# A change to a kernel

A Trainium2 kernel in Tile for eight cores. Each change is traced through the code before it is run; then its result is given, and at the end why.

## The inputs

From the reference program:

~~~python
D_MODEL = 2048
BATCH = 1
SEQ = 256
DEPTH = 1
MLSTM_HEADS = 4
MLSTM_QK_DIM = 256
MLSTM_V_DIM = 512
MLSTM_QK_WIDTH = MLSTM_HEADS * MLSTM_QK_DIM
MLSTM_WIDTH = MLSTM_HEADS * MLSTM_V_DIM
CHUNK = 64
N_GATE_COLS = 4 * MLSTM_HEADS
LRU_WIDTH = D_MODEL
LRU_BLOCKS = 16
LRU_BLOCK_DIM = LRU_WIDTH // LRU_BLOCKS
LRU_C = 8.0
CONV_W = 4
CONV_LEFT = 2
N_DIR = 2
NORM_EPS = 1e-6
N_IN = 2 * MLSTM_QK_WIDTH + 3 * MLSTM_WIDTH + N_GATE_COLS + 2 * LRU_WIDTH + 2 * D_MODEL
kernel_name = "hybrid_mlstm_rglru_gated_parallel_encoder"
_drawn_inputs = setup_float32
def setup_float32(seed: int = 0) -> dict:
    key = jax.random.key(0)
    ks = jax.random.split(key, 16)
    f32 = jnp.float32
    nrm = lambda k, shape, scale: jax.random.normal(k, shape, f32) * scale
    x = jax.random.normal(ks[0], (BATCH, SEQ, D_MODEL), f32)
    norm_g = 1.0 + nrm(ks[1], (DEPTH, D_MODEL), 0.02)
    w_in = nrm(ks[2], (DEPTH, D_MODEL, N_IN), D_MODEL ** -0.5)
    i_bias = nrm(ks[3], (DEPTH, 2 * MLSTM_HEADS), 0.1)
    f_bias = 3.0 + 3.0 * jax.random.uniform(ks[4], (DEPTH, 2 * MLSTM_HEADS), f32)
    b_if = jnp.concatenate([i_bias, f_bias], axis=-1)
    head_g = 1.0 + nrm(ks[5], (DEPTH, MLSTM_WIDTH), 0.02)
    conv_w = nrm(ks[6], (DEPTH, CONV_W, LRU_WIDTH), CONV_W ** -0.5)
    conv_b = nrm(ks[7], (DEPTH, LRU_WIDTH), 0.02)
    w_rg = nrm(ks[8], (DEPTH, N_DIR, 2, LRU_BLOCKS, LRU_BLOCK_DIM, LRU_BLOCK_DIM), LRU_BLOCK_DIM ** -0.5)
    b_rg = nrm(ks[9], (DEPTH, N_DIR, 2, LRU_WIDTH), 0.02)
    u = jax.random.uniform(ks[10], (DEPTH, N_DIR, LRU_WIDTH), f32, 0.9, 0.999)
    lru_lambda = jnp.log(u) - jnp.log1p(-u)
    w_branch_a = nrm(ks[11], (DEPTH, MLSTM_WIDTH, D_MODEL), MLSTM_WIDTH ** -0.5)
    w_branch_b = nrm(ks[12], (DEPTH, LRU_WIDTH, D_MODEL), LRU_WIDTH ** -0.5)
    w_out = nrm(ks[13], (DEPTH, D_MODEL, D_MODEL), D_MODEL ** -0.5)
    final_g = 1.0 + nrm(ks[14], (D_MODEL,), 0.02)
    return {"x": x, "norm_g": norm_g, "w_in": w_in, "b_if": b_if, "head_g": head_g,
            "conv_w": conv_w, "conv_b": conv_b, "w_rg": w_rg, "b_rg": b_rg,
            "lru_lambda": lru_lambda, "w_branch_a": w_branch_a, "w_branch_b": w_branch_b,
            "w_out": w_out, "final_g": final_g}
def setup_float32(seed=0):
    import zlib
    import numpy as np
    out = dict(_drawn_inputs(seed))
    spreads = {}
    factors = {'norm_g': 4.261, 'head_g': 8.0, 'b_rg': 8.0, 'final_g': 2.783}
    for name, (base, spread) in spreads.items():
        noise = np.random.default_rng([zlib.crc32(name.encode()), seed]).standard_normal(out[name].shape)
        drawn = base * np.exp(spread * noise) if base else spread * noise
        out[name] = __import__('jax').numpy.asarray(drawn.astype(out[name].dtype))
    for name, factor in factors.items():
        out[name] = (out[name] * factor).astype(out[name].dtype)
    return out
def setup_inputs():
    return {k: jnp.asarray(v).astype(jnp.bfloat16) for k, v in setup_float32(0).items()}
~~~

## The kernel

This version passes the check below.

~~~python
import concourse.bass as bass
from concourse import mybir
from concourse.kernels.custom_comms.operand import DstId, remote_transfer
from concourse.libnrt import (
    PhysicalAddress,
    get_dma_mask_from_physical,
    logical_to_physical_core_id,
)
GROUPS = [list(range(8))]
RANK = ("core_a", "core_b", "hbm")
BF = mybir.dt.bfloat16
F32 = mybir.dt.float32
F32R = mybir.dt.float32r
ALU = mybir.AluOpType
ACT = mybir.ActivationFunctionType
P = 128
EPS = 1e-6
NEG = -1e30
DEPTH = 3
def input_shard_spec():
    return {
        "head_g": (None, RANK),
        "conv_w": (None, None, RANK),
        "conv_b": (None, RANK),
        "w_rg": (None, None, None, RANK, None, None),
        "b_rg": (None, None, None, RANK),
        "lru_lambda": (None, None, RANK),
        "w_branch_a": (None, None, RANK),
        "w_branch_b": (None, None, RANK),
        "w_out": (None, None, RANK),
        "final_g": (RANK,),
    }
def _phys(arm):
    return [
        logical_to_physical_core_id(q, arm.node_id_4 & 1, trn_type="TRN2")
        for q in range(128)
    ]
def _to(arm, rank, mask, sem, src, dst):
    lg = arm.logical % 128
    pd = _phys(arm)[lg - lg % 8 + rank]
    reach = get_dma_mask_from_physical(arm.pa.phys, pd)
    mask = mask & reach
    assert mask, (lg, rank)
    pa = PhysicalAddress.from_phys(pd)
    return remote_transfer(
        dst_ids=[DstId(rid=pa.rid, pnc=pa.pnc)],
        dma_engine_mask=mask,
        remote_sem=sem.sem,
        src=src,
        dst=dst,
    )
def _engines_to0(arm):
    ph = _phys(arm)
    base = arm.logical % 128 - arm.logical % 8
    return sum(bin(get_dma_mask_from_physical(ph[base + q], ph[base])).count("1") for q in range(8))
def kernel(tc, ins, outs):
    nc = tc.nc
    out = outs[0]
    POOL = mybir.EngineType.Pool
    with (
        tc.sbuf_pool(name="sb", bufs=1) as sb,
        tc.sbuf_pool(name="wp", bufs=1) as wp,
        tc.psum_pool(name="pj", bufs=3) as pj,
        tc.psum_pool(name="tp", bufs=2) as tp,
        tc.psum_pool(name="ms", bufs=3) as ms,
    ):
        def T(shape, dt, name):
            return sb.tile(shape, dt, name=name)
        qk = T([P, 2, 2, 256], F32R, "qk")
        ssr = T([P, 2], F32, "ssr")
        Ya = T([P, 8, 512], BF, "Ya")
        Yb = T([P, 8, 512], BF, "Yb")
        Mg = [T([P, 8, 2, P], BF, "Mg0"), T([P, 8, P], BF, "Mg1"), T([P, 8, P], BF, "Mg2")]
        Rt = [T([P, 8, 256], BF, f"Rt{t}") for t in range(2)]
        Rs = [T([P, 8, t + 1], F32, f"Rs{t}") for t in range(2)]
        for t in range(2):
            nc.vector.memset(Rt[t][:], 0.0)
            nc.vector.memset(Rs[t][:], 0.0)
        with tc.collective(
            replica_groups=GROUPS,
            shared_outs=[t[:] for t in [qk, ssr, Ya, Yb] + Mg + Rt + Rs],
            sems=11,
        ) as cc, tc.manual_schedule():
            _body(tc, nc, ins, out, cc, T, wp, pj, tp, ms, qk, ssr, Ya, Yb, Mg, Rt, Rs, POOL)
def _body(tc, nc, ins, out, cc, T, wp, pj, tp, ms, qk, ssr, Ya, Yb, Mg, Rt, Rs, POOL):
    early = tc.sbuf_pool(name="early", bufs=1)
    eb = early.__enter__()
    def E(shape, dt, name):
        return eb.tile(shape, dt, name=name)
    V, S, G, PE = nc.vector, nc.scalar, nc.gpsimd, nc.tensor
    AX = mybir.AxisListType
    sems = cc.sems
    x = ins["x"][0].rearrange("(t p) d -> p t d", p=P)
    win = ins["w_in"][0].rearrange("(k p) n -> p k n", p=P)
    xt = E([P, 2, 2048], BF, "xt")
    def xload(c):
        nc.sync.dma_start(out=xt[:, :, c * 512:(c + 1) * 512], in_=x[:, :, c * 512:(c + 1) * 512])
    for c in range(4):
        xload(c)
    pid = nc.sync.partition_id()
    wt_ = E([P, P], BF, "wt_")
    V.memset(wt_[:], 1.0)
    pidv = nc.vector.partition_id()
    pidg = nc.gpsimd.partition_id()
    wps = pj.tile([P, P], F32, name="p")
    def warmup(n):
        for _ in range(n):
            PE.matmul(wps[:], lhsT=wt_[:], rhs=wt_[:], start=True, stop=True)
    ng = E([16, P], BF, "ng")
    vr = T([24, P], BF, "vr")
    r2 = lambda ap: ap.rearrange("(b p) -> b p", p=P)
    nc.scalar.dma_start(out=ng[:], in_=ins["norm_g"][0].rearrange("(k p) -> k p", p=P))
    nc.scalar.dma_start(out=vr[20:24], in_=ins["lru_lambda"][0].rearrange("d (b p) -> (d b) p", p=P))
    nc.scalar.dma_start(out=vr[2:10], in_=ins["conv_w"][0].rearrange("t (b p) -> (t b) p", p=P))
    loads = []
    def load(dst, src, after=None):
        i = nc.sync.dma_start(out=dst, in_=src)
        for dep in ([loads[-DEPTH if len(loads) > 5 else -DEPTH - 1]] if len(loads) >= DEPTH + 1 else []) + ([after] if after else []):
            tc.add_manual_dep(
                i.ins, dep.ins.name,
                mybir.DependencyInfo(mybir.DependencyClass.Sync, mybir.DependencyReason.DATA),
                reason="bounded number of loads in flight, behind exchanges that are due")
        loads.append(i)
        return i
    wsl = [wp.tile([P, 16, 256], BF, name=f"w{i}") for i in range(6)]
    def whalf(slot, view, h, after=None):
        load(wsl[slot][:, h * 8:h * 8 + 8], view[:, h * 8:h * 8 + 8], after)
    def wload(slot, view, after=None):
        whalf(slot, view, 0, after)
        whalf(slot, view, 1)
        return wsl[slot]
    def cols(base):
        return win[:, :, bass.ds(pid * 256 + base, 256)]
    def rows(name):
        return ins[name][0].rearrange("(k p) n -> p k n", p=P)
    wxb = wsl[1]
    for q in range(4):
        load(wxb[:, q * 4:q * 4 + 4], cols(8208)[:, q * 4:q * 4 + 4])
    wv = wload(0, cols(2048))
    wqk = wload(2, win[:, :, bass.ds((pid % 2) * 1024 + (pid // 2) * 256, 256)])
    wg = T([P, 16, 16], BF, "wg")
    load(wg[:], win[:, :, 8192:8208])
    wrg = T([P, 2, 2, 2, P], BF, "wrg")
    for d in range(2):
        load(wrg[:, d], ins["w_rg"][0, d].rearrange("g b c e -> c g b e"))
    wzb = wload(3, cols(10256))
    wo = wload(4, cols(4096))
    idb = T([P, P], BF, "idb")
    idf = T([P, P], F32, "idf")
    zf = T([P, P], F32, "zf")
    ones_b = T([P, P], BF, "ones_b")
    up = T([P, P], BF, "up")
    lo = T([P, P], BF, "lo")
    mkF = T([P, 256], F32, "mkF")
    mkB = T([P, 256], F32, "mkB")
    quart = T([P, 1], F32, "quart")
    mhalf = T([P, 2], F32, "mhalf")
    warm = T([P, 1], F32, "warm")
    G.memset(ones_b[:], 1.0)
    G.memset(quart[:], 0.25 + 2.0 ** -25)
    G.memset(mhalf[:], -0.5)
    S.activation(warm[:], quart[:], ACT.Softplus)
    G.affine_select(out=idb[:], in_=ones_b[:], pattern=[[-1, P]], compare_op=ALU.is_equal,
                    fill=0.0, base=0, channel_multiplier=1)
    G.dma_start(out=vr[10:12], in_=r2(ins["conv_b"][0]))
    G.dma_start(out=vr[12:20], in_=ins["b_rg"][0].rearrange("d g (b p) -> (d g b) p", p=P))
    G.dma_start(out=vr[0:2], in_=r2(ins["head_g"][0]))
    bif = T([P, 16], BF, "bif")
    G.dma_start(out=bif[:], in_=ins["b_if"][0].partition_broadcast(P))
    fg = T([P, 256], BF, "fg")
    G.dma_start(out=fg[:], in_=ins["final_g"][:].partition_broadcast(P))
    G.tensor_copy(idf[:], idb[:])
    id2 = T([P, P], BF, "id2")
    G.tensor_tensor(out=id2[:], in0=idb[:], in1=idb[:], op=ALU.add)
    G.affine_select(out=up[:], in_=ones_b[:], pattern=[[1, P]], compare_op=ALU.is_ge,
                    fill=0.0, base=0, channel_multiplier=-1)
    G.affine_select(out=lo[:], in_=ones_b[:], pattern=[[-1, P]], compare_op=ALU.is_ge,
                    fill=0.0, base=0, channel_multiplier=1)
    xpad = T([P, 2, 260], F32, "xpad")
    G.memset(xpad[:], 0.0)
    warmup(20)
    gp = ms.tile([P, 64], BF, name="m")
    PE.transpose(gp[:, 0:16], ng[:], idb[:16, :16])
    gcol = T([P, 16], F32, "gcol")
    V.tensor_copy(gcol[:], gp[:, 0:16])
    hT = T([P, 16, 256], BF, "hT")
    hR = E([P, 16, 256], F32R, "hR")
    sq = T([P, 2, 2], F32, "sq")
    junk = [E([P, 1024], BF, f"junk{i}") for i in range(2)]
    pts = [tp.tile([P, 4, 256], BF, name="t") if i < 2 else ms.tile([P, 4, 256], BF, name="m") for i in range(4)]
    def transposes(k4):
        for kk in range(4):
            c = (k4 * 4 + kk) * P
            for t in range(2):
                PE.transpose(pts[k4][:, kk, t * P:(t + 1) * P], xt[:, t, c:c + P], idb[:])
    def evacs(dst, k4, k0=0, k1=4):
        for kk in range(k0, k1):
            k = k4 * 4 + kk
            if k4 % 2:
                S.activation(dst[:, k, :], pts[k4][:, kk, :], ACT.Copy, scale=gcol[:, k:k + 1])
            else:
                V.tensor_scalar(dst[:, k, :], pts[k4][:, kk, :], gcol[:, k:k + 1], None, op0=ALU.mult)
    def sumsq_s(t, h):
        S.activation(junk[0][:], xt[:, t, h * 1024:(h + 1) * 1024], ACT.Square, accum_out=sq[:, h, t:t + 1])
    def sumsq_v(t, h):
        xv = xt[:, t, h * 1024:(h + 1) * 1024]
        V.scalar_tensor_tensor(out=junk[1][:], in0=xv, scalar=1.0, in1=xv,
                               op0=ALU.mult, op1=ALU.mult, accum_out=sq[:, h, t:t + 1])
    pxb = [pj.tile([P, 256], F32, name="p") for _ in range(2)]
    def xbmm(k0, k1):
        for c in range(2):
            for k in range(k0, k1):
                PE.matmul(pxb[c][:], lhsT=wxb[:, k, c * P:(c + 1) * P], rhs=hT[:, k, :],
                          start=(k == 0), stop=(k == 15))
    for k4 in range(4):
        transposes(k4)
    warmup(8)
    evacs(hT, 0)
    evacs(hT, 1)
    sumsq_v(1, 0)
    evacs(hT, 2)
    evacs(hT, 3)
    sumsq_s(0, 0)
    for q in range(4):
        xbmm(q * 4, q * 4 + 4)
        if q == 2:
            PE.transpose(gp[:, 32:56], vr[:], idb[:24, :24])
    sumsq_v(1, 1)
    sumsq_v(0, 1)
    rst = T([P, 2], F32, "rst")
    V.tensor_tensor(out=rst[:], in0=sq[:, 0], in1=sq[:, 1], op=ALU.add)
    V.tensor_scalar(rst[:], rst[:], 1.0 / 2048, EPS, op0=ALU.mult, op1=ALU.add)
    vec = T([P, 24], F32, "vec")
    V.tensor_copy(vec[:], gp[:, 32:56])
    lam = vec[:, 20:24]
    brh = T([P, 8], F32, "brh")
    V.tensor_scalar(brh[:], vec[:, 12:20], 0.5, None, op0=ALU.mult)
    hg4 = T([P, 2], F32, "hg4")
    V.tensor_scalar(hg4[:], vec[:, 0:2], 0.25, None, op0=ALU.mult)
    le = T([P, 4], F32, "le")
    S.activation(le[:], lam, ACT.Softplus, scale=-1.0)
    rstd = T([P, 2], F32, "rstd")
    G.tensor_tensor(out=rstd[:], in0=rst[:], in1=mhalf[:], op=ALU.pow)
    G.memset(zf[:], 0.0)
    G.memset(mkF[:], 0.0)
    G.memset(mkB[:], 0.0)
    G.affine_select(out=mkF[:, P:], in_=zf[:], pattern=[[-1, P]], compare_op=ALU.is_ge,
                    fill=NEG, base=0, channel_multiplier=1)
    G.affine_select(out=mkB[:, :P], in_=zf[:], pattern=[[1, P]], compare_op=ALU.is_ge,
                    fill=NEG, base=0, channel_multiplier=-1)
    class Proj:
        def __init__(self, w, rhs=hT):
            self.ps = pj.tile([P, 2, 256], F32, name="p")
            self.w, self.rhs = w, rhs
        def mm(self, c, k0=0, k1=16):
            for k in range(k0, k1):
                PE.matmul(self.ps[:, c, :], lhsT=self.w[:, k, c * P:(c + 1) * P], rhs=self.rhs[:, k, :],
                          start=(k == 0), stop=(k == 15))
    rp = ms.tile([P, 256], F32, name="m")
    for t in range(2):
        PE.transpose(rp[:, t * P:(t + 1) * P], rstd[:, t:t + 1].to_broadcast([P, P]), idf[:])
    evacs(hR, 1)
    evacs(hR, 3)
    rrow = T([P, 256], F32, "rrow")
    V.tensor_copy(rrow[:], rp[:])
    rrow2 = rrow[:].unsqueeze(1).to_broadcast([P, 2, 256])
    for b in range(2):
        V.tensor_tensor(out=xpad[:, b, 2:258], in0=pxb[b][:], in1=rrow[:], op=ALU.mult)
    vg = [pj.tile([P, 256], F32, name="p") for _ in range(2)]
    for kh in range(2):
        for t in range(2):
            for k in range(kh * 8, kh * 8 + 8):
                PE.matmul(vg[t][:], lhsT=hT[:, k, t * P:(t + 1) * P], rhs=wv[:, k, :],
                          start=(k == 0), stop=(k == 15))
    xc = T([P, 2, 256], BF, "xc")
    acc = [T([P, 2, 256], F32, f"acc{i}") for i in range(2)]
    cw = lambda t, b: vec[:, 2 + 2 * t + b:3 + 2 * t + b]
    for b in range(2):
        S.activation(acc[0][:, b], xpad[:, b, 0:256], ACT.Identity, scale=cw(0, b),
                     bias=vec[:, 10 + b:11 + b])
    evacs(hR, 0)
    evacs(hR, 2)
    hc = T([P, 4], F32, "hc")
    V.tensor_scalar(hc[:], le[:], -4.0, None, op0=ALU.mult)
    for b in range(2):
        V.scalar_tensor_tensor(out=acc[1][:, b], in0=xpad[:, b, 1:257], scalar=cw(1, b),
                               in1=acc[0][:, b], op0=ALU.mult, op1=ALU.add)
    for b in range(2):
        V.scalar_tensor_tensor(out=acc[0][:, b], in0=xpad[:, b, 2:258], scalar=cw(2, b),
                               in1=acc[1][:, b], op0=ALU.mult, op1=ALU.add)
    for b in range(2):
        V.scalar_tensor_tensor(out=xc[:, b], in0=xpad[:, b, 3:259], scalar=cw(3, b),
                               in1=acc[0][:, b], op0=ALU.mult, op1=ALU.add)
    xo = T([P, 2, 256], BF, "xo")
    G.tensor_copy(xo[:], xt[:, :, bass.ds(pidg * 256, 256)])
    wR = E([P, 16, 256], F32R, "wR")
    G.tensor_copy(wR[:, 0:4, :], wqk[:, 0:4, :])
    S.copy(wR[:, 4:8, :], wqk[:, 4:8, :])
    G.tensor_copy(wR[:, 8:12, :], wqk[:, 8:12, :])
    S.copy(wR[:, 12:16, :], wqk[:, 12:16, :])
    vb = [T([P, 256], BF, f"vb{t}") for t in range(2)]
    for t in range(2):
        S.activation(vb[t][:], vg[t][:, 0:256], ACT.Copy, scale=rstd[:, t:t + 1])
    pqk = Proj(wR, hR)
    pqk.mm(0)
    pg = ms.tile([P, 2, 16], F32, name="m")
    for t in range(2):
        for k in range(16):
            PE.matmul(pg[:, t, :], lhsT=hT[:, k, t * P:(t + 1) * P], rhs=wg[:, k, :],
                      start=(k == 0), stop=(k == 15))
    gt = T([P, 2, 4], F32, "gt")
    hsel = bass.ds(pidv // 2, 4, step=4)
    gr = [T([P, 16], F32, f"gr{t}") for t in range(2)]
    for t in range(2):
        V.scalar_tensor_tensor(out=gr[t][:], in0=pg[:, t, :], scalar=rstd[:, t:t + 1], in1=bif[:],
                               op0=ALU.mult, op1=ALU.add)
    for t in range(2):
        V.tensor_copy(gt[:, t, :], gr[t][:, hsel])
    ig, fgt = gt[:, :, 0:2], gt[:, :, 2:4]
    fe = T([P, 2, 2], F32, "fe")
    S.activation(fe[:], fgt, ACT.Softplus, scale=-1.0)
    lfs = T([P, 3, 2, 2], BF, "lfs")
    lr = T([P, 2, 2], F32, "lr")
    V.tensor_copy(lfs[:, 0], fe[:])
    V.tensor_tensor(out=lr[:], in0=fe[:], in1=lfs[:, 0], op=ALU.subtract)
    V.tensor_copy(lfs[:, 1], lr[:])
    V.tensor_tensor(out=lfs[:, 2], in0=lr[:], in1=lfs[:, 1], op=ALU.subtract)
    th = T([P, 2, 2, 512], F32, "th")
    a = T([P, 2, 512], F32, "a")
    def gates(g):
        for d in range(2):
            gp2 = ms.tile([P, 2, 256], F32, name="m")
            for b in range(2):
                PE.matmul(gp2[:, b, :], lhsT=wrg[:, d, g, b, :], rhs=xc[:, b, :], start=True, stop=True)
            for b in range(2):
                S.activation(th[:, d, g, b * 256:(b + 1) * 256], gp2[:, b, :], ACT.Tanh,
                             scale=0.5, bias=brh[:, d * 4 + g * 2 + b:d * 4 + g * 2 + b + 1])
    gates(0)
    for d in range(2):
        for b in range(2):
            sl = slice(b * 256, (b + 1) * 256)
            h_ = hc[:, d * 2 + b:d * 2 + b + 1]
            S.activation(a[:, d, sl], th[:, d, 0, sl], ACT.Exp, scale=h_, bias=h_)
    pqk.mm(1)
    bp = ms.tile([P, 2, 2, 3], F32, name="m")
    part = lambda t, d: lfs[:, :, t, d]
    PE.matmul(bp[:, 0, 0, :], lhsT=up[:], rhs=part(0, 0), start=True, stop=True)
    PE.matmul(bp[:, 1, 0, :], lhsT=up[:], rhs=part(1, 0), start=True, stop=False)
    PE.matmul(bp[:, 1, 0, :], lhsT=ones_b[:], rhs=part(0, 0), start=False, stop=True)
    PE.matmul(bp[:, 1, 1, :], lhsT=lo[:], rhs=part(1, 1), start=True, stop=True)
    PE.matmul(bp[:, 0, 1, :], lhsT=lo[:], rhs=part(0, 1), start=True, stop=False)
    PE.matmul(bp[:, 0, 1, :], lhsT=ones_b[:], rhs=part(1, 1), start=False, stop=True)
    bc = T([P, 2, 2], F32, "bc")
    V.tensor_reduce(out=bc[:], in_=bp[:], axis=AX.X, op=ALU.add)
    ac = T([P, 2, 2], F32, "ac")
    V.tensor_tensor(out=ac[:], in0=ig, in1=bc[:], op=ALU.add)
    mqk = T([P, 2, 256], F32R, "mqk")
    imqk = V.tensor_tensor(out=mqk[:], in0=pqk.ps[:], in1=rrow2, op=ALU.mult)
    early.__exit__(None, None, None)
    late = tc.sbuf_pool(name="late", bufs=1)
    lb = late.__enter__()
    def L(shape, dt, name):
        return lb.tile(shape, dt, name=name)
    for arm in tc.SwitchCoreId([POOL], n=256):
        r = arm.logical % 8
        cc.remote_dma_fused([
            _to(arm, r, 0x00FF, sems[0], mqk[:], qk[:, r & 1]),
            _to(arm, r ^ 1, 0xFF00, sems[0], mqk[:], qk[:, r & 1]),
        ])
    cc.wait_inc(sems[0], 16, acquire=[qk[:]])
    wz = wload(5, cols(6144), after=imqk)
    wga = wload(1, cols(12304))
    wgb = wload(0, cols(14352))
    wbb = wsl[2]
    whalf(2, rows("w_branch_b"), 0)
    def evac(ps, name):
        e = L([P, 2, 256], BF, name)
        V.tensor_tensor(out=e[:], in0=ps[:], in1=rrow2, op=ALU.mult)
        return e
    def tanh_half(e, name):
        t_ = L([P, 2, 256], BF, name)
        S.activation(t_[:], e[:], ACT.Tanh, scale=0.5)
        return t_
    fl = lambda t_: t_[:].rearrange("p c s -> p (c s)")
    pzb = Proj(wzb)
    pzb.mm(0, 0, 6)
    ap_ = ms.tile([P, 2, 256], F32, name="m")
    for d in range(2):
        for t in range(2):
            PE.transpose(ap_[:, d, t * P:(t + 1) * P],
                         ac[:, t, d:d + 1].to_broadcast([P, P]), idf[:])
    pzb.mm(0, 6, 16)
    am = T([P, 4, 256], F32, "am")
    wt = gm = am
    mrow = T([P, 4], F32, "mrow")
    nm = T([P, 4], F32, "nm")
    den = T([P, 4], F32, "den")
    blocks = [
        (0, 0, 0, slice(0, P), mkF[:, P:]),
        (1, 0, 1, slice(0, 256), mkF[:]),
        (2, 1, 0, slice(0, 256), mkB[:]),
        (3, 1, 1, slice(P, 256), mkB[:, :P]),
    ]
    for i, d, j, r, mk in blocks:
        V.tensor_tensor(out=am[:, i, r], in0=ap_[:, d, r], in1=mk, op=ALU.add)
    for i, d, j, r, mk in blocks:
        V.tensor_reduce(out=mrow[:, i:i + 1], in_=am[:, i, r], axis=AX.X, op=ALU.max)
    V.tensor_scalar(mrow[:], mrow[:], 0.0, None, op0=ALU.max)
    V.tensor_scalar(nm[:], mrow[:], -1.0, None, op0=ALU.mult)
    bd = bc[:].rearrange("p t d -> p d t")
    em = T([P, 4], F32, "em")
    V.tensor_tensor(out=em[:].rearrange("p (d t) -> p d t", d=2),
                    in0=bd, in1=mrow[:].rearrange("p (d t) -> p d t", d=2), op=ALU.subtract)
    for i, d, j, r, mk in blocks:
        S.activation(wt[:, i, r], am[:, i, r], ACT.Exp, bias=nm[:, i:i + 1])
    S.activation(em[:], em[:], ACT.Exp)
    a2 = T([P, 2, 512], F32, "a2")
    for d in range(2):
        V.scalar_tensor_tensor(out=a2[:, d], in0=a[:, d], scalar=1.0, in1=a[:, d],
                               op0=ALU.min, op1=ALU.mult)
    gates(1)
    sp = ms.tile([P, 2, 256], F32, name="m")
    for j in range(2):
        for dt in range(2):
            PE.matmul(sp[:, j, :], lhsT=qk[:, 0, dt, j * P:(j + 1) * P], rhs=qk[:, 1, dt, :],
                      start=(dt == 0), stop=(dt == 1))
    pzb.mm(1)
    po = Proj(wo)
    po.mm(0)
    for i, d, j, r, mk in blocks:
        V.scalar_tensor_tensor(out=gm[:, i, r], in0=sp[:, j, r], scalar=1.0 / 16, in1=wt[:, i, r],
                               op0=ALU.mult, op1=ALU.mult, accum_out=den[:, i:i + 1])
    V.scalar_tensor_tensor(out=nm[:], in0=den[:], scalar=-1.0, in1=den[:], op0=ALU.mult, op1=ALU.max)
    V.tensor_tensor(out=nm[:], in0=nm[:], in1=em[:], op=ALU.max)
    rd = T([P, 4], F32, "rd")
    V.reciprocal(rd[:], nm[:])
    pm = L([P, 2, 256], BF, "pm")
    V.tensor_scalar(pm[:, 0, :], gm[:, 2, :], rd[:, 2:3], None, op0=ALU.mult)
    V.tensor_scalar(pm[:, 1, :], gm[:, 1, :], rd[:, 1:2], None, op0=ALU.mult)
    V.scalar_tensor_tensor(out=pm[:, 0, :P], in0=gm[:, 0, :P], scalar=rd[:, 0:1], in1=pm[:, 0, :P],
                           op0=ALU.mult, op1=ALU.add)
    V.scalar_tensor_tensor(out=pm[:, 1, P:], in0=gm[:, 3, P:], scalar=rd[:, 3:4], in1=pm[:, 1, P:],
                           op0=ALU.mult, op1=ALU.add)
    zb = evac(pzb.ps, "zb")
    u = T([P, 2, 512], F32, "u")
    xcf = xc[:].rearrange("p b s -> p (b s)")
    ptp = tp.tile([P, 2, 256], BF, name="t")
    for s in range(2):
        for j in range(2):
            PE.transpose(ptp[:, s, j * P:(j + 1) * P], pm[:, j, s * P:(s + 1) * P], idb[:])
    pT = L([P, 2, 256], BF, "pT")
    S.copy(pT[:], ptp[:])
    tzb = tanh_half(zb, "tzb")
    S.activation(a2[:, 0], a2[:, 0], ACT.Sqrt, bias=quart[:], scale=-0.25)
    for d in range(2):
        V.scalar_tensor_tensor(out=u[:, d], in0=th[:, d, 1], scalar=1.0, in1=xcf, op0=ALU.add, op1=ALU.mult)
    gzb = L([P, 512], BF, "gzb")
    V.scalar_tensor_tensor(out=gzb[:], in0=fl(tzb), scalar=1.0, in1=fl(zb), op0=ALU.add, op1=ALU.mult)
    po.mm(1)
    hp = ms.tile([P, 2, 256], F32, name="m")
    for c in range(2):
        for s in range(2):
            PE.matmul(hp[:, c, :], lhsT=vb[s][:, c * P:(c + 1) * P], rhs=pT[:, s, :],
                      start=(s == 0), stop=(s == 1))
    hsq = L([P, 2, 256], BF, "hsq")
    S.activation(hsq[:], hp[:], ACT.Square)
    S.activation(a2[:, 1], a2[:, 1], ACT.Sqrt, bias=quart[:], scale=-0.25)
    o = evac(po.ps, "o")
    to = tanh_half(o, "to")
    pz = Proj(wz)
    pz.mm(0)
    sp2 = ms.tile([P, 2], F32, name="m")
    for j in range(2):
        for c in range(2):
            PE.matmul(sp2[:, j:j + 1], lhsT=hsq[:, c, j * P:(j + 1) * P], rhs=ones_b[:, 0:1],
                      start=(c == 0), stop=(c == 1))
    hl = T([P, 2, 512], F32, "hl")
    def scan(d):
        V.tensor_tensor(out=u[:, d], in0=u[:, d], in1=a2[:, d], op=ALU.mult)
        for b in range(2):
            sl = slice(b * 256, (b + 1) * 256)
            rev = slice(None, None, -1 if d else 1)
            V.tensor_tensor_scan(out=hl[:, d, sl][:, rev], data0=a[:, d, sl][:, rev],
                                 data1=u[:, d, sl][:, rev], initial=0.0, op0=ALU.mult, op1=ALU.add)
    scan(0)
    ssl = T([P, 2], F32, "ssl")
    issl = V.tensor_copy(ssl[:], sp2[:])
    for arm in tc.SwitchCoreId([POOL], n=256):
        r = arm.logical % 8
        cc.remote_dma_fused([_to(arm, r ^ 1, 0xFFFF, sems[1], ssl[:], ssr[:])])
    cc.wait_inc(sems[1], 16, acquire=[ssr[:]])
    whalf(2, rows("w_branch_b"), 1, after=issl)
    pz.mm(1)
    scan(1)
    hn = T([P, 2], F32, "hn")
    V.tensor_tensor(out=hn[:], in0=ssl[:], in1=ssr[:], op=ALU.add)
    V.tensor_scalar(hn[:], hn[:], 1.0 / 512, EPS, op0=ALU.mult, op1=ALU.add)
    hr = T([P, 2], F32, "hr")
    G.tensor_tensor(out=hr[:], in0=hn[:], in1=mhalf[:], op=ALU.pow)
    hb = T([P, 512], F32, "hb")
    V.tensor_tensor(out=hb[:], in0=hl[:, 0], in1=hl[:, 1], op=ALU.add)
    yb = L([P, 512], BF, "yb")
    iyb = V.scalar_tensor_tensor(out=yb[:], in0=hb[:], scalar=0.5, in1=gzb[:], op0=ALU.mult, op1=ALU.mult)
    inc = cc.remote_dma_broadcast_einops(Yb[:], yb[:], remote_sem=sems[2], repeat="R p f -> S p R f")
    cc.wait_inc(sems[2], inc, acquire=[Yb[:]])
    wba = wload(3, rows("w_branch_a"))
    z = evac(pz.ps, "z")
    tz = tanh_half(z, "tz")
    pga = Proj(wga)
    pga.mm(0)
    hrp = ms.tile([P, 256], F32, name="m")
    for t in range(2):
        PE.transpose(hrp[:, t * P:(t + 1) * P], hr[:, t:t + 1].to_broadcast([P, P]), idf[:])
    pga.mm(1)
    hrr = L([P, 256], F32, "hrr")
    S.copy(hrr[:], hrp[:])
    gz = L([P, 512], F32, "gz")
    V.scalar_tensor_tensor(out=gz[:], in0=fl(tz), scalar=1.0, in1=fl(z), op0=ALU.add, op1=ALU.mult)
    V.scalar_tensor_tensor(out=gz[:], in0=fl(to), scalar=1.0, in1=gz[:], op0=ALU.add, op1=ALU.mult)
    hs = L([P, 2, 256], F32, "hs")
    ya = L([P, 512], BF, "ya")
    for c in range(2):
        V.scalar_tensor_tensor(out=hs[:, c], in0=hp[:, c], scalar=hg4[:, c:c + 1], in1=hrr[:],
                               op0=ALU.mult, op1=ALU.mult)
    iya = V.tensor_tensor(out=ya[:], in0=fl(hs), in1=gz[:], op=ALU.mult)
    inc = cc.remote_dma_broadcast_einops(Ya[:], ya[:], remote_sem=sems[3], repeat="R p f -> S p R f")
    cc.wait_inc(sems[3], inc, acquire=[Ya[:]])
    pgb = Proj(wgb)
    pgb.mm(0)
    pgb.mm(1)
    ga = evac(pga.ps, "ga")
    tga = tanh_half(ga, "tga")
    gb = evac(pgb.ps, "gb")
    tgb = tanh_half(gb, "tgb")
    wout = wload(4, rows("w_out"), after=iya)
    warm2 = T([P, 1], F32, "warm2")
    S.activation(warm2[:], quart[:], ACT.Sqrt)
    epsc = T([P, 1], F32, "epsc")
    G.memset(epsc[:], EPS)
    def branch(ps, w, Y, c, t):
        for k in range(16):
            PE.matmul(ps, lhsT=w[:, k, c * P:(c + 1) * P],
                      rhs=Y[:, k // 2, (k % 2) * 256 + t * P:(k % 2) * 256 + (t + 1) * P],
                      start=(k == 0), stop=(k == 15))
    def gated(dst, g, ps):
        V.scalar_tensor_tensor(out=dst, in0=g, scalar=1.0, in1=ps, op0=ALU.add, op1=ALU.mult)
    def merged(i, t, cs, m2, psa):
        m1 = L([P, len(cs), P], F32, f"m1{i}")
        gated(m1[:], tga[:, cs[0]:cs[-1] + 1, t * P:(t + 1) * P], psa)
        m = L([P, len(cs) * P], BF, f"mm{i}")
        V.tensor_tensor(out=m[:].rearrange("p (c s) -> p c s", s=P), in0=m1[:], in1=m2, op=ALU.add)
        if len(cs) == 2:
            dst, src, pat = Mg[i][:].rearrange("p r c s -> p r (c s)"), m[:], "R p f -> S p R f"
        else:
            dst, src, pat = Mg[i][:], m[:], "R p f -> S p R f"
        inc = cc.remote_dma_broadcast_einops(dst, src, remote_sem=sems[4 + i], repeat=pat)
        cc.wait_inc(sems[4 + i], inc, acquire=[Mg[i][:]])
    m2 = [L([P, 2, P], F32, f"m2{t}") for t in range(2)]
    for t in range(2):
        psb = pj.tile([P, 2, P], F32, name="p")
        for c in range(2):
            branch(psb[:, c, :], wbb, Yb, c, t)
        gated(m2[t][:], tgb[:, :, t * P:(t + 1) * P], psb[:])
        if t == 0:
            psa = pj.tile([P, 2, P], F32, name="p")
            for c in range(2):
                branch(psa[:, c, :], wba, Ya, c, t)
            merged(0, 0, [0, 1], m2[0][:], psa[:])
        else:
            for c in range(2):
                psa = pj.tile([P, 1, P], F32, name="p")
                branch(psa[:, 0, :], wba, Ya, c, t)
                merged(1 + c, 1, [c], m2[1][:, c:c + 1, :], psa[:])
    op0 = pj.tile([P, 256], F32, name="p")
    op1 = [tp.tile([P, P], F32, name="t") for _ in range(2)]
    PE.matmul(op0[:], lhsT=id2[:], rhs=xo[:, 0, :], start=True, stop=False)
    for c in range(2):
        for r in range(8):
            PE.matmul(op0[:], lhsT=Mg[0][:, r, c, :], rhs=wout[:, r * 2 + c, :],
                      start=False, stop=(c == 1 and r == 7))
    for h in range(2):
        PE.matmul(op1[h][:], lhsT=id2[:], rhs=xo[:, 1, h * P:(h + 1) * P], start=True, stop=False)
    for c in range(2):
        for h in range(2):
            for r in range(8):
                PE.matmul(op1[h][:], lhsT=Mg[1 + c][:, r, :], rhs=wout[:, r * 2 + c, h * P:(h + 1) * P],
                          start=False, stop=(c == 1 and r == 7))
    yss = [T([P, n], F32, f"yss{n}") for n in (1, 2)]
    sd = [L([P, 256], BF, "sd0"), L([P, P], BF, "sd1"), L([P, P], BF, "sd2")]
    fo = [L([P, 8, 256], BF, f"fo{t}") for t in range(2)]
    fs = T([P, 2], F32, "fs")
    fr = T([P, 2], F32, "fr")
    def scaled(i, ps, f0, f1):
        V.scalar_tensor_tensor(out=sd[i][:], in0=ps, scalar=0.5, in1=fg[:, f0:f1], op0=ALU.mult, op1=ALU.mult)
    def square(dst, i, ps):
        jk = L([P, ps.shape[-1]], BF, f"jk{i}")
        S.activation(jk[:], ps, ACT.Square, scale=0.5, accum_out=dst)
    def to0(arm, i, src, dst):
        cc.remote_dma_fused([_to(arm, 0, 0xFFFF, sems[i], src, dst)])
    def arrived(arm, i, dst):
        cc.wait_inc(sems[i], _engines_to0(arm), acquire=[dst])
    of = out[0].rearrange("(t p) (r f) -> t p r f", p=P, f=256)
    def rms(t, src):
        V.tensor_reduce(out=fs[:, t:t + 1], in_=src, axis=AX.XY, op=ALU.add)
        S.activation(fs[:, t:t + 1], fs[:, t:t + 1], ACT.Sqrt, scale=1.0 / 2048, bias=epsc[:])
        V.reciprocal(fr[:, t:t + 1], fs[:, t:t + 1])
    def store(t, rs):
        V.tensor_scalar(fo[t][:, rs], Rt[t][:, rs], fr[:, t:t + 1], None, op0=ALU.mult)
        nc.sync.dma_start(out=of[t][:, rs], in_=fo[t][:, rs])
    square(yss[0][:], 0, op0[:])
    scaled(0, op0[:], 0, 256)
    for arm in tc.SwitchCoreId([POOL], n=256):
        r = arm.logical % 8
        to0(arm, 7, yss[0][:], Rs[0][:, r])
        to0(arm, 8, sd[0][:], Rt[0][:, r])
        if r == 0:
            arrived(arm, 7, Rs[0][:])
            arrived(arm, 8, Rt[0][:])
    rms(0, Rs[0][:])
    scaled(1, op1[0][:], 0, P)
    square(yss[1][:, 0:1], 1, op1[0][:])
    store(0, slice(0, 4))
    square(yss[1][:, 1:2], 2, op1[1][:])
    scaled(2, op1[1][:], P, 256)
    for arm in tc.SwitchCoreId([POOL], n=256):
        r = arm.logical % 8
        to0(arm, 9, sd[1][:], Rt[1][:, r, 0:P])
        to0(arm, 10, yss[1][:], Rs[1][:, r])
        to0(arm, 9, sd[2][:], Rt[1][:, r, P:256])
        if r == 0:
            arrived(arm, 10, Rs[1][:])
            arrived(arm, 9, Rt[1][:])
            arrived(arm, 9, Rt[1][:])
    store(0, slice(4, 8))
    rms(1, Rs[1][:])
    for rr in range(4):
        store(1, slice(rr * 2, rr * 2 + 2))
    late.__exit__(None, None, None)
~~~

## The check

Each version is built for the chip and then run in the instruction-level simulator with its race detector on. The run must end, and the outputs must be finite and agree with the reference within bounds. A version can fail by a data race, a semaphore race, a deadlock, NaN or inf, wrong values, a read of memory that it has not written, or a refusal by the build. The simulator fills memory that was never written with NaN and refuses most reads of bytes that still belong to an earlier tile. Tile gives a tile its slot at its first write; tiles of one tag take their slots in the order in which the code first writes them, while other ready work may be reordered; a deadlock over slots is found when the kernel is built.

## Change 1, to the kernel above

~~~diff
--- before.py
+++ after.py
@@ -73,9 +73,6 @@
         Mg = [T([P, 8, 2, P], BF, "Mg0"), T([P, 8, P], BF, "Mg1"), T([P, 8, P], BF, "Mg2")]
         Rt = [T([P, 8, 256], BF, f"Rt{t}") for t in range(2)]
         Rs = [T([P, 8, t + 1], F32, f"Rs{t}") for t in range(2)]
-        for t in range(2):
-            nc.vector.memset(Rt[t][:], 0.0)
-            nc.vector.memset(Rs[t][:], 0.0)
         with tc.collective(
             replica_groups=GROUPS,
             shared_outs=[t[:] for t in [qk, ssr, Ya, Yb] + Mg + Rt + Rs],
~~~

### Trace

1. Inventory. The diff has one hunk, in `kernel`. It drops the two-trip loop with `nc.vector.memset(Rt[t][:], 0.0)` and `nc.vector.memset(Rs[t][:], 0.0)`, four Vector writes in all. The tiles touched are Rt0 and Rt1, each [128, 8, 256] BF (4096 bytes per partition), Rs0 [128, 8, 1] F32 (32 bytes) and Rs1 [128, 8, 2] F32 (64 bytes). No semaphore, pool, tag, shape or PSUM bank changes.

2. Do the tiles still exist when they are shared? They are still created by `T(...)` and listed in `shared_outs=[t[:] for t in [qk, ssr, Ya, Yb] + Mg + Rt + Rs]`. `qk`, `ssr`, `Ya`, `Yb` and `Mg` stand in the same list with no local write before it, so being unwritten at that point is already an accepted form for a shared tile. Each of the four has its own name in `sb`, so none shares a slot, and the total space is unchanged.

3. Did a wait go away with the block? The memsets carried only the dependency from Vector to the opening of the collective. No explicit semaphore is tied to them. Removing a local write cannot add a conflict with an incoming remote write; it removes one possible pair.

4. Who writes Rs0 now? The only write is `to0(arm, 7, yss[0][:], Rs[0][:, r])`. Inside it, `_to(arm, 0, 0xFFFF, ...)` names rank 0 as destination whatever the sender. For r = 0, core 0 fills its own column 0; for r = 3, core 3 fills column 3 on core 0; for r = 7, column 7 on core 0. Core 0 thus has all 8 columns written, and cores 1 to 7 have none.

5. Who writes Rt0? `to0(arm, 8, sd[0][:], Rt[0][:, r])` fills rows r = 0..7 of 256 columns, again only on core 0. For Rt1, semaphore 9 carries `Rt[1][:, r, 0:P]` and `Rt[1][:, r, P:256]`, which together cover 256 columns per r. Rs1 gets `Rs[1][:, r]`, two values per r. All of these land on core 0, so full coverage holds there.

6. Are the reads on core 0 ordered? `if r == 0:` runs `arrived(arm, 7, Rs[0][:])` and `arrived(arm, 8, Rt[0][:])`, each waiting for `_engines_to0(arm)`, the sum of engine bits over eight senders. The second exchange waits once on 10 and twice on 9, matching two transfers per sender on 9. Core 0 therefore reads `Rs` and `Rt` only after arrival, and its values do not depend on the zeros. This closes core 0.

7. Do cores 1 to 7 skip the reads? The switch closes after the `if r == 0` block. `rms(0, Rs[0][:])` stands outside it, at the indentation of `_body`, so every core runs it. On core 1 its first instruction, `V.tensor_reduce(out=fs[:, t:t + 1], in_=src, axis=AX.XY, op=ALU.add)`, takes all 8 words of Rs0 per partition. Nothing has written those words on core 1: the memset is gone, and step 4 shows no transfer to that rank. The read is of never-written SBUF.

8. Could another line supply these bytes on core 1? `Rs` occurs in `shared_outs`, in the `to0` destinations, in the `arrived` acquires under r == 0 and in `rms`. An acquire writes no data, and it does not run on core 1 anyway. The suspicion stands.

9. What follows on core 1? The fill is NaN, so `fs` becomes NaN; `ACT.Sqrt`, with its bias of EPS, and `V.reciprocal` carry it into `fr`. `store(0, slice(0, 4))` then multiplies unwritten Rt0 rows 0..3 by `fr` and sends them to `of`. The same happens with `rms(1, ...)` and the four `store(1, ...)` trips. With the memsets, those cores computed 0 times 1/sqrt(1e-6), which is finite.

10. Weighing. No new race, wait cycle or space problem appears. On seven of eight cores the `tensor_reduce` of Rs0 meets unwritten memory on every schedule, ahead of any output. The NaN in the arithmetic and in those cores' outputs is a consequence of that read, so it ranks second as a label. The forecast is a failure at the read of never-written memory.

Verdict before the run: it reads memory that it has not written, or goes out of bounds (chance of passing: 5 in 100).

### Result

The version read memory that it had not written, or went out of bounds.

~~~text
concourse.bass_interp.WorkerFailure: Worker process crashed during simulation: 3 (exit code 1), 4 (exit code 1), 5 (exit code 1), 6 (exit code 1), 7 (exit code 1), 8 (exit code 1)
Worker 3 raised RuntimeError: Attempt to read data for sbuf tensor Rs0_118 (id: 15) accessed memory that's uninitialized
(The other workers' errors are in this exception's `raised`, and on stderr.)
~~~

## Why change 1 failed

Another version passed the same check. Against the failing version:

~~~diff
--- before.py
+++ after.py
@@ -365,6 +365,9 @@
             _to(arm, r ^ 1, 0xFF00, sems[0], mqk[:], qk[:, r & 1]),
         ])
     cc.wait_inc(sems[0], 16, acquire=[qk[:]])
+    for t in range(2):
+        G.memset(Rt[t][:], 0.0)
+        G.memset(Rs[t][:], 0.0)
     wz = wload(5, cols(6144), after=imqk)
     wga = wload(1, cols(12304))
     wgb = wload(0, cols(14352))
~~~

The message names `Rs0`. Its only data writer after the change is `to0(arm, 7, yss[0][:], Rs[0][:, r])`, and `to0` always calls `_to(arm, 0, ...)`, so all eight columns land on rank 0. The read `rms(0, Rs[0][:])` stands outside `if r == 0`, so every core executes its `V.tensor_reduce`. On ranks 1 to 7 those 8 words per partition have no writer, and the checker refuses the read. The rule, stated in the check and the message, is that memory must be written before it is read. The declared arrivals cannot help: `cc.wait_inc` makes this core's later reads and writes of the acquired buffer wait for a count, and supplies no data.

The repair's `G.memset(Rs[t][:], 0.0)` removes the reported read. `G.memset(Rt[t][:], 0.0)` does the same for the `store` reads of `Rt`. The zeros go in long before the sends to rank 0, whose data overwrites them there in full.

In the code, rank 0's result never depends on the zeros, and nothing that ranks 1 to 7 compute from the unwritten tiles goes back to it. The passing version leaves zero-based outputs on those ranks, so likely only rank 0's output matters. The repair then only satisfies the check, and a chip would compute the same on rank 0 (not run).

The trace in hindsight. The forecast was right. Step 7 decided it: `rms(0, Rs[0][:])` lies outside the `r == 0` block while step 4 shows every transfer going to rank 0. Recounted: Rt 8 × 256 × 2 = 4096 bytes, Rs0 32 and Rs1 64 bytes; two announced counts on semaphore 9 against two transfers per sender. The NaN path of step 9 was not reached, since the simulator stopped at the read; step 10 ranked it behind. The result settles which fault comes first. It lists six crashed workers, where step 10 predicts seven ranks; the list does not say whether the remaining one was stopped earlier. The passing version has no such NaN path, because all four tiles are zeroed.

To carry over. When a memset of a buffer filled by remote writes is removed, list for each rank who writes those bytes, and check whether the reads stand inside the same rank condition as the arrivals.
